# A change to a kernel

A Trainium2 kernel in raw Bass. Each change is traced through the code before it is run; then its result is given, and at the end why.

## The inputs

From the reference program:

~~~python
D_MODEL = 1024
BATCH = 1
SEQ = 256
DEPTH = 2
DEC_BATCH = 1
DEC_SEQ = 64
PAST_LEN = 128
CHUNK = 64
Q_BLOCK = 128
HEAD_DIM = 64
MIX_WIDTH = D_MODEL
H_MEM = 4
MEM_WIDTH = H_MEM * HEAD_DIM
SELF_WIDTH = MIX_WIDTH - MEM_WIDTH
H_A = SELF_WIDTH // (2 * HEAD_DIM)
H_B = SELF_WIDTH // HEAD_DIM
N_MEM = 256
N_BUCKETS = 32
REL_MAX_DIST = 128
D_FF = ((8 * D_MODEL // 3 + 127) // 128) * 128
N_A = DEPTH // 2
N_B = DEPTH - N_A
EPS = 1e-6
NEG_INF = -1e30
SCALE = HEAD_DIM ** -0.5
kernel_name = 'yoco_diff_fox_streaming_step'
~~~

The reference program's inputs, by name, type and shape:

~~~text
x_prompt: float32 [1, 256, 1024]
x_sample: float32 [1, 64, 1024]
mem_prompt: float32 [1, 256, 1024]
cache_a_k: float32 [1, 1, 128, 6, 2, 64]
cache_a_v: float32 [1, 1, 128, 6, 128]
cache_b_k: float32 [1, 128, 12, 64]
cache_b_v: float32 [1, 128, 12, 64]
cache_b_logf: float32 [1, 128, 12]
cache_mem_k: float32 [2, 1, 256, 4, 64]
cache_mem_v: float32 [2, 1, 256, 4, 64]
rel_table: float32 [32, 6]
g_ffn1: float32 [2, 1024]
w_ffn1_in: float32 [2, 1024, 5632]
w_ffn1_out: float32 [2, 2816, 1024]
g_attn: float32 [2, 1024]
g_ffn2: float32 [2, 1024]
w_ffn2_in: float32 [2, 1024, 5632]
w_ffn2_out: float32 [2, 2816, 1024]
w_out: float32 [2, 1024, 1024]
g_mem: float32 [2, 1024]
w_mkv: float32 [2, 1024, 512]
g_qm: float32 [2, 64]
g_km: float32 [2, 64]
w_in_a: float32 [1, 1024, 2560]
g_qa: float32 [1, 64]
g_ka: float32 [1, 64]
lam_q1: float32 [1, 64]
lam_k1: float32 [1, 64]
lam_q2: float32 [1, 64]
lam_k2: float32 [1, 64]
g_sub: float32 [1, 128]
w_in_b: float32 [1, 1024, 1024]
g_qb: float32 [1, 64]
g_kv: float32 [1024]
w_kv: float32 [1024, 1548]
b_f: float32 [12]
g_kb: float32 [64]
~~~

## The kernel

This version passes the check below. Parts that the changes do not touch are left out, as marked.

~~~python
import math
from contextlib import ExitStack
import concourse.bass as bass
import numpy as np
from concourse import mybir
F32 = mybir.dt.float32
F32R = mybir.dt.float32r
ALU = mybir.AluOpType
ACT = mybir.ActivationFunctionType
AX = mybir.AxisListType
P = 128
D = 1024
# ... lines 13 to 15 left out
ROWS_P, ROWS_S, PAST, N_MEM = 256, 64, 128, 256
R = ROWS_P + ROWS_S
HD = 64
H_A, H_B, H_MEM = 6, 12, 4
N_BUCKETS = 32
EPS = 1e-6
SCALE = HD ** -0.5
NEG = -1e30
LAM_INIT = 0.8 - 0.6 * math.exp(-0.3 * 0)
BLK = KD * 256
BLK_OUT = (KF // 2) * P
NREL = ROWS_P + P - 1
GAIN = {n: KD * i for i, n in enumerate(
# ... lines 29 to 36 left out
PAIR0, TILE0, XN0 = {}, {}, {}
# ... lines 38 to 48 left out
IN_MS = ("pa_q", "pb_m")
HEAD_FREE = {"mkv0": 0, "mkv1": 1, "pa_k": 2, "pa_q": 2, "pa_m": 3, "sub": 5, "kv": 6, "pb_m": 7, "pb_q": 7}
AUX0 = {"mkv0": 0}
# ... lines 52 to 60 left out
WF = KD * HD + HD
def offsets(sizes):
    at, table = 0, {}
    for name, n in sizes:
        table[name] = (at, n)
        at += n
    return table, at
EARLY_AT, EARLY = offsets([("gain", NGAIN), ("ones_d", 1), ("eps", 1), ("ident", P)])
# ... lines 69 to 81 stand in the diff
                                (512, 0, 384), (640, 1, 128), (768, 1, 256), (896, 1, 384)],
                          turned=(512, 512)))
    memory.append(dict(kind="mem_s", tile=6, q=[6, 7], segs=[(4, 0, 0, 0, 256), (4, 1, 0, 512, 256)],
                       turn=[(0, 0, 0), (128, 1, 0), (512, 0, 128), (640, 1, 128)], turned=(256, 256)))
    for t in (6, 7):
        memory.append(dict(kind="mem", tile=t, q=[t] * 4,
                           segs=[(c, c // 2, 256 * (c % 2), 256 * c, 256) for c in range(4)],
                           turn=[(0, 0, 0), (128, 1, 0), (256, 0, 128), (384, 1, 128),
# ... lines 90 to 97 left out
UNITS = [attention_units(0), attention_units(1)]
NU = len(UNITS[0])
# ... lines 100 to 102 left out
def encoder_kernel(nc, a):
    ctx = ExitStack()
    with ctx:
        def sb(name, shape, dt=F32, where=ctx):
            return where.enter_context(nc.sbuf_tensor(name, shape, dt))
        def sem(name):
            return ctx.enter_context(nc.semaphore(name))
# ... lines 110 to 120 left out
            hlo = sb("hlo", [P, KF, R], F32R, region)
        with ExitStack() as region:
            wfs = sb("wfs", [P, WF], F32R, region)
        with ExitStack() as region:
            sb("below", [P, 14 * R], F32, region)
            dec = sb("dec", [P, DEC], F32R, region)
        qk = sb("qk", [P, 14, R])
        vT = sb("vT", [P, 6, R])
        mixhi = sb("mixhi", [P, KD, R], F32R)
        mixlo = sb("mixlo", [P, KD, R], F32R)
# ... lines 131 to 139 stand in the diff
        with ExitStack() as region:
            gate = sb("gate", [P, 2, R], F32, region)
# ... lines 142 to 145 left out
            lt = sb("lt", [P, 6, 3, H_B], F32, region)
            sq = sb("sq", [P, 2, R], F32, region)
# ... lines 148 to 154 stand in the diff
        hsq_hi = sb("hsq_hi", [P, 2, R], F32R)
        hsq_lo = sb("hsq_lo", [P, 2, R], F32R)
        with ExitStack() as region:
            memhi = sb("memhi", [P, KD, N_MEM], F32R, region)
            memlo = sb("memlo", [P, KD, N_MEM], F32R, region)
        with ExitStack() as region:
            bias8 = sb("bias8", [P, H_A, 256], F32, region)
        kbT = sb("kbT", [P, 6, R])
        vrow = sb("vrow", [P, 3, 768])
        with ExitStack() as region:
# ... lines 165 to 167 left out
        ckT = sb("ckT", [P, 6, PAST])
        cv = sb("cv", [P, 768])
        kmT = sb("kmT", [P, 2, 2, N_MEM])
# ... lines 171 to 177 left out
        cmk = sb("cmk", [P, 2, N_MEM])
# ... lines 179 to 186 left out
        lam = sb("lam", [P, 4])
        nb = sb("nb", [P, 2, 5])
        sm = sb("sm", [P, 2, 5])
        rc = sb("rc", [P, 2, 5])
        lf = sb("lf", [P, 3, H_B])
        lf8 = sb("lf8", [P, 4, H_B])
        lf8_hi = sb("lf8_hi", [P, 3 * H_B + P], F32R)
# ... lines 194 to 200 stand in the diff
        def part(array, offsets, name):
            o, n = offsets[name]
            return array[:, o:o + n]
        ident, gain, ones_d, epsc = (part(early, EARLY_AT, n) for n in ("ident", "gain", "ones_d", "eps"))
        selq, selo, spread = (part(select, SELECT_AT, n) for n in ("selq", "selo", "spread"))
        causal, zero, bfb, clf = (part(late, LATE_AT, n) for n in ("causal", "zero", "bf", "clf"))
        def out_tile_of(t):
            return qk[:, t if t < 6 else t + 6, :]
        def tile_a(j):
            return qk[:, 6 + j, :] if j < 6 else qk[:, j - 6, :] if j < 12 else vT[:, j - 12, :] if j < 18 else qk[:, j - 6, :]
# ... lines 211 to 218 left out
        acc_ready = sem("acc_ready")
# ... lines 220 to 233 left out
        aux_free = sem("aux_free")
# ... lines 235 to 238 left out
        s_ready = sem("s_ready")
        s_taken = sem("s_taken")
# ... lines 241 to 246 stand in the diff
        pt_ready = sem("pt_ready")
        pt_first = sem("pt_first")
# ... lines 249 to 258 left out
        zeroed = sem("zeroed")
# ... lines 260 to 295 left out
        d_bias = sem("d_bias")
# ... lines 297 to 308 left out
        def _(sp):
# ... lines 310 to 329 left out
            for q, (k0, k1) in enumerate(START):
                own = slice(256 * k0, 256 * k1)
# ... lines 332 to 396 left out
        def _(pe):
# ... lines 398 to 452 left out
            def projection(stage, w, groups, tiles, xin=(xhi, xlo), norm_at=0, after=None, before=None, within=None):
                n0, t0, x0 = PAIR0[stage], TILE0[stage], XN0[stage]
                for j in range(tiles):
                    if before:
                        before(j)
                    pair, slot, col = j // 4, (j // 2) % 2, j % 2
# ... lines 459 to 553 left out
            def ffn_out(stage, after=None):
                n0, t0 = PAIR0[stage], TILE0[stage]
                h0 = {"out0": 0, "out1": KF, "out2": 2 * KF, "out3": 3 * KF}[stage]
                def body(i, first):
                    for q in range(2):
                        for slot in range(2):
# ... lines 560 to 570 left out
                            last.then_inc(acc_ready if slot else half_used, 1)
# ... lines 572 to 580 left out
            def attention(layer):
                units, u0 = UNITS[layer], NU * layer
                def scores(i):
                    if i >= len(units):
# ... lines 585 to 595 stand in the diff
                        if fox and n == 0:
                            pe.wait_ge(s_taken, 2 * (u - 2) + 2)
# ... lines 598 to 629 stand in the diff
                    diff = unit["kind"] == "diff"
                    for n, (at, b, to) in enumerate(unit["turn"]):
# ... lines 632 to 638 stand in the diff
                                pe.wait_ge(pads_clear, 3 * layer + min(i + 1 - 3 * layer, 3))
                            pe.wait_ge(aux_free, aux_by[layer][i])
# ... lines 641 to 655 stand in the diff
                def values(i):
                    unit, u = units[i], u0 + i
# ... lines 658 to 662 left out
                    own = slice(t * P, (t + 1) * P)
                    two = [slice(0, HD), slice(HD, P)]
                    def weights_of(lo, n, h):
# ... lines 666 to 672 left out
                    elif unit["kind"] == "mem":
                        for c in range(2):
                            for h in range(2):
                                at = (t - 6) * P + h * HD
                                last = mm(OB[two[h], 0:256], vm[:, layer, c, at:at + HD], weights_of(512 * c, 4, h),
                                          start=c == 0, stop=c == 1)
                    elif unit["kind"] == "fox":
                        for v, out, lo, n, start, stop in ((vrow[:, 0], 0, 0, 4, True, False), (vrow[:, 1], 2, 4, 2, False, True),
                                                           (cv, 4, 6, 1, True, False), (vrow[:, 2], 4, 7, 1, False, True)):
                            for h in range(2):
                                at = t * P + h * HD
# ... lines 684 to 692 left out
                def sub_rows(tiles):
                    for t in tiles:
                        if t == 0:
                            pe.wait_ge(hr_ready, HNORM["sub"][0] + 1)
                            pe.wait_ge(s_taken, 18)
# ... lines 698 to 833 left out
            V_CHUNKS = [(0, P), (P, P), (256, 64)]
# ... lines 835 to 961 left out
        def _(act):
# ... lines 963 to 1104 left out
            def attention(layer):
# ... lines 1106 to 1144 left out
                def out_copy(i):
# ... lines 1146 to 1149 left out
                    else:
                        w = R if unit["kind"] == "fox" else ROWS_P
                        dst, o = out_tile_of(unit["tile"])[:, 0:w], OB[:, 0:w]
                    nc.scalar.activation(dst, o, ACT.Copy).then_inc(o_taken, 1)
                def copy_rest(i):
                    unit, u = units[i], u0 + i
                    lo, w = 512, unit["turned"][1]
# ... lines 1157 to 1223 left out
            for q, (k0, k1) in enumerate(START):
                own = slice(256 * k0, 256 * k1)
# ... lines 1226 to 1259 left out
            nc.scalar.activation(lam[:, 2:4], lam[:, 0:2], ACT.Exp).then_inc(lam_exp, 1)
# ... lines 1261 to 1264 left out
            def before_last(j):
# ... lines 1266 to 1269 left out
                act.wait_ge(aux_free, f)
                act.wait_ge(aux_ready, f + 1)
                nc.scalar.activation(vrow[0:64, 2, 0:512], aux[f % 2][0:64, 0:512], ACT.Copy).then_inc(aux_free, 1)
            projection("pa", R, [("pa_k", 0), ("pa_q", 6), ("pa_m", 18)], 20, tile_a, {7: "pa_k", 13: "pa_q"}, True,
                       before=before_last)
# ... lines 1275 to 1280 left out
            act.wait_ge(acc_ready, TILE0["kv"])
# ... lines 1282 to 1284 left out
            for k in range(KD):
                if k == 4:
                    act.wait_ge(acc_ready, TILE0["kv"] + 12)
                input_hi(x[:, k, :], xhi[:, k, :], "ffn1_1", k)
            split_hi(1, PAIR0["in2"], BLK, acc_ready, TILE0["in2"])
            def tail_kv():
                act.wait_ge(lf_step, 1)
                nc.scalar.preload_act_table_set("natural_log_exp_and_others")
                nc.scalar.activation(lt[:, 1], lt[:, 0], ACT.Exp, scale=-1.0).then_inc(lf_act, 1)
# ... lines 1294 to 1297 left out
            ffn_in("in2", lambda i: tail_kv() if i == 1 else None)
            ffn_out("out2", "attn_1", "pb")
# ... lines 1300 to 1306 stand in the diff
                    nc.scalar.activation(dec[0:H_B, lo:lo + w], aux[f % 2][0:H_B, 0:w], ACT.Copy
                                         ).then_inc(dec_hi, 1)
# ... lines 1309 to 1315 left out
        def _(dve):
            tt, stt, ts = nc.vector.tensor_tensor, nc.vector.scalar_tensor_tensor, nc.vector.tensor_scalar
            chain = [0]
            def link(ins):
                ins.then_inc(dve_chain, 1)
                chain[0] += 1
                dve.wait_ge(dve_chain, chain[0])
# ... lines 1323 to 1328 left out
            def split_half(stage, q):
                slot, half = q // 2, slice(q % 2 * BLK // 2, (q % 2 + 1) * BLK // 2)
# ... lines 1331 to 1345 left out
            def row_norm(stage, w):
                v, half = newton(MS[:, 0:w], P, w, (rt0, rt1, rt2))
                stt(out=r[:, 0:w], in0=v, scalar=-3.0, in1=half, op0=ALU.add, op1=ALU.mult).then_inc(r_ready, 1)
                dve.wait_ge(r_ready, NORM[stage] + 1)
            def head_root(hn, w, tmp=(rt0, rt1, rt2)):
                src = MS if hn in IN_MS else HS
                v, half = newton(src[0:64, 0:w], 64, w, tmp)
                val = tmp[0]
                stt(out=val[0:64, 0:w], in0=v, scalar=-3.0, in1=half, op0=ALU.add, op1=ALU.mult)
                link(stt(out=rs[0:64, 0:w], in0=v, scalar=-3.0, in1=half, op0=ALU.add, op1=ALU.mult))
                tt(rs[32:64, 0:w], val[32:64, 0:w], f32(rs[32:64, 0:w]), ALU.subtract).then_inc(hr_ready, 1)
            def head_scale(hn, f0, dst, g, w, tiles=None):
                for n, j in enumerate(range(HNORM[hn][1]) if tiles is None else tiles):
# ... lines 1359 to 1371 stand in the diff
            def take_values(f0, tiles, chunks, dst):
                f = f0
                for c, (_, n) in enumerate(chunks):
                    for v0 in range(0, tiles, 4):
                        m = min(4, tiles - v0) * P
                        take_slot(f, dst(c)[0:n, v0 * P:v0 * P + m], n, 0, m)
                        f += 1
                return f
# ... lines 1380 to 1388 stand in the diff
            def inputs_lo(stage, gname, src, w, lo=xlo, hi=xhi, tiles=range(KD)):
                for k in tiles:
                    dve.wait_ge(xn_hi, XN0[stage] + k + 1)
                    input_lo(src(k), GAIN[gname] + k, k, w, lo, hi)
            def projection(stage, w, tiles, dst, roots_at, late_split=False, after=None, early_split=False,
# ... lines 1394 to 1402 left out
                for j in range(tiles):
                    pair, slot, col = j // 4, (j // 2) % 2, j % 2
                    if before:
                        before(j)
                    dve.wait_ge(acc_ready, t0 + j + 1)
                    tt(dst(j), banks[(t0 + j) % 4][:, 0:w], r[:, 0:w],
                       ALU.mult).then_inc(acc_free, 1)
# ... lines 1410 to 1419 left out
            def ffn_in(stage, after=None, within=None):
# ... lines 1421 to 1424 left out
                def body(i, size, at=None):
                    spare = stage == "in0" and isinstance(i, int) and i == 1
                    for c in range(2):
                        dve.wait_ge(acc_ready, t0 + 4 * i + c + 1)
                        tt(gate[:, c, :], banks[4 + c if spare else c][:, 0:R], r[:], ALU.mult).then_inc(acc_free, 1)
# ... lines 1430 to 1455 left out
            def ffn_out(stage, gname, xn, after=None):
                n0, t0 = PAIR0[stage], TILE0[stage]
                def body(i, size):
                    for q in range(2):
# ... lines 1460 to 1465 left out
                        stt(out=xd, in0=banks[q][:, 0:R].unsqueeze(1), scalar=0.5, in1=xd,
                            op0=ALU.mult, op1=ALU.add).then_inc(acc_free, 1)
# ... lines 1468 to 1486 left out
            def mix_out(stage, layer, gname, xn):
                n0, t0 = PAIR0[stage], TILE0[stage]
                for j in range(8):
                    pair, slot, col = j // 4, (j // 2) % 2, j % 2
                    for q in (0, 1) if j == 0 else () if j == 1 else (j,):
                        dve.wait_ge(acc_ready, t0 + q + 1)
                        tt(x[:, q, :], banks[(t0 + q) % 4][:, 0:R], x[:, q, :], ALU.add).then_inc(acc_free, 1)
# ... lines 1494 to 1499 left out
            def attention(layer):
                units, u0 = UNITS[layer], NU * layer
                def maxima(i, bank):
                    if i >= len(units):
                        return
                    unit, u = units[i], u0 + i
                    if bank == 0 and u >= 3:
                        dve.wait_ge(pt_ready, u - 2)
                    dve.wait_ge(s_ready, 2 * u + bank + 1)
                    for n, (c, b, at, to, keys) in enumerate(unit["segs"]):
# ... lines 1510 to 1523 stand in the diff
                    if i >= len(units):
                        return
                    unit, u = units[i], u0 + i
                    own = [n for n, seg in enumerate(unit["segs"]) if seg[1] == bank]
                    n0, n1 = own[0], own[-1] + 1
                    dve.wait_ge(exp_done, 2 * u + bank + 1)
                    last = nc.vector.reciprocal(rc[:, u % 2, n0:n1], sm[:, u % 2, n0:n1])
                    if (unit["kind"] == "diff" or bank == 1) and not scaled:
                        last.then_inc(rc_ready, 1)
                        return
                    link(last)
                    for n in own:
                        _, _, _, at, keys = unit["segs"][n]
# ... lines 1537 to 1542 stand in the diff
                    n = len(unit["segs"])
                    nc.vector.reciprocal(rc[:, u % 2, 0:n], sm[:, u % 2, 0:n]).then_inc(rc_ready, 1)
                    dve.wait_ge(rc_ready, u + 4)
                    for n, (_, bank, _, at, keys) in enumerate(unit["segs"]):
                        if bank == 0:
                            v = ew[u % 3][:, at:at + keys]
                            last = ts(v, v, rc[:, u % 2, n:n + 1], None, ALU.mult)
                    last.then_inc(w_first, 1)
                def copy_second(i):
                    unit, u = units[i], u0 + i
# ... lines 1553 to 1555 left out
                    if unit["kind"] == "diff":
                        dst, src = pt[:, u % 2, 256:512], aux[1][:, 0:256]
                    else:
                        w = unit["turned"][1]
                        dst, src = pt[:, u % 2, 512:512 + w], aux[1][:, 0:w]
                    nc.vector.tensor_copy(dst, src).then_inc(pt_second, 1)
                def out_tile(i):
# ... lines 1563 to 1565 left out
                    if unit["kind"] == "mem_s":
                        dst, o = qk[:, 12:14, ROWS_P:R], OB[:, 0:P].rearrange("p (c r) -> p c r", c=2)
                    else:
                        w = R if unit["kind"] in ("fox", "diff") else ROWS_P
                        dst, o = out_tile_of(t)[:, 0:w], OB[:, 0:w]
                    nc.vector.tensor_copy(dst, o).then_inc(o_taken, 1)
                def sub_scale(tiles):
                    for t in tiles:
                        dve.wait_ge(sub_row, t + 1)
                        o = out_tile_of(t)
                        stt(out=o, in0=o, scalar=gsub[:, 0:1], in1=banks[ROW_BANK[t]][:, 0:R],
                            op0=ALU.mult, op1=ALU.mult).then_inc(sub_scaled, 1)
# ... lines 1578 to 1581 left out
                    invert(0, 0)
                    invert(0, 1)
# ... lines 1584 to 1590 stand in the diff
                        if i < 8:
                            copy_second(i)
                        invert(i + 1, 0)
# ... lines 1594 to 1603 stand in the diff
                        if i != 7:
                            out_tile(i)
                        if i == 8:
                            sub_scale(range(6))
                            for t in (4, 5):
                                dve.wait_ge(sub_hi, t + 1)
                                tt(mixlo[:, t, :], out_tile_of(t), f32(mixhi[:, t, :]), ALU.subtract).then_inc(sub_rest, 1)
                        if i == 1:
                            head_root("pa_m", R)
# ... lines 1613 to 1660 left out
            for q, (k0, k1) in enumerate(START):
                own = slice(256 * k0, 256 * k1)
# ... lines 1663 to 1688 left out
            def hgain(name):
                return gain[:, HGAIN[name]:HGAIN[name] + 1]
            def memory_in(i):
                if i == 0:
                    inputs_lo("mkv0", "mem0", lambda k: memt[:, k, :], N_MEM, memlo, memhi)
                if i == 1:
                    dve.wait_ge(trel_ready, 1)
                    ts(trel[:], HS[0:H_A, 0:NREL + 1], 1.0 / SCALE, None, ALU.mult).then_inc(bias_in, 1)
                if i == 2:
# ... lines 1698 to 1700 left out
                    nc.vector.tensor_reduce(lam[:, 0:2], lamt[:], AX.X, ALU.add).then_inc(lam_sum, 1)
# ... lines 1702 to 1705 left out
            def left_mkv(d):
# ... lines 1707 to 1714 left out
                else:
                    head_scale(st, AUX0[st] + 2, lambda j: kmT[:, layer, j, :], lambda j: hgain(f"km{layer}"), N_MEM)
                if d == 1:
                    head_root("mkv1", N_MEM)
                if d == 2:
                    nc.vector.memset(vrow[64:128, 2, :], 0.0)
                    dve.wait_ge(lam_exp, 1)
# ... lines 1722 to 1731 stand in the diff
            maxima_a, inverse_a, attention_a = attention(0)
            maxima_b, inverse_b, attention_b = attention(1)
            def after_pa(j):
                if 11 <= j < 14:
# ... lines 1736 to 1744 stand in the diff
                        take_slot(AUX0["pa_v"] + c, vrow[:, c, 0:512], P, 0, 512)
            def before_last(j):
# ... lines 1747 to 1750 left out
                dve.wait_ge(aux_free, f + 3)
                dve.wait_ge(aux_ready, f + 4)
                nc.vector.tensor_copy(vrow[:, 0:2, 512:768], aux[(f + 3) % 2][:, 0:512].rearrange("p (c v) -> p c v", c=2)
                                      ).then_inc(aux_free, 1)
            projection("pa", R, 20, tile_a, {8: "pa_k", 14: "pa_q"}, True, after_pa, before=before_last)
# ... lines 1756 to 1760 left out
            low = slice(32, 32 + H_B)
# ... lines 1762 to 1772 left out
            tt(zT, zT, r[0:H_B, :], ALU.mult).then_inc(aux_free, 1)
            def tail_kv(i, j):
# ... lines 1775 to 1780 left out
                if i == 1 and j == 3:
# ... lines 1782 to 1785 left out
                    last.then_inc(aux_free, 1)
# ... lines 1787 to 1816 left out
            def decays_lo(j):
                if j != 3:
                    return
                for q, (lo, w) in enumerate(((0, 384), (384, 448))):
                    f = AUX0["dec"] + q
                    dve.wait_ge(dec_hi, q + 1)
                    tt(dec[32:32 + H_B, lo:lo + w], aux[f % 2][0:H_B, 0:w], f32(dec[0:H_B, lo:lo + w]), ALU.subtract
                       ).then_inc(aux_free, 1)
# ... lines 1825 to 1839 left out
        def _(pool):
# ... lines 1841 to 1852 left out
            def head_squares_lo(hn, src, w, written, count, tiles=None):
                for j in range(HNORM[hn][1]) if tiles is None else tiles:
# ... lines 1855 to 1858 left out
                    nc.gpsimd.tensor_tensor(hsq[:, 0:w], src(j), src(j), ALU.mult).then_inc(hsq_raw, 1)
                    pool.wait_ge(hsq_raw, s + 1)
                    if s >= 2:
                        pool.wait_ge(hstat, s - 1)
                    pool.wait_ge(hsq_ready, s + 1)
# ... lines 1864 to 1871 stand in the diff
                units, u0 = UNITS[layer], NU * layer
                def normalise(i):
                    if i >= len(units):
                        return
                    unit, u = units[i], u0 + i
# ... lines 1877 to 1890 stand in the diff
                    pool.wait_ge(rc_ready, u + (7 if layer == 0 else 5 if i == 0 else 4))
                    for n, (_, b, _, at, keys) in enumerate(unit["segs"]):
                        if b == 1:
                            v = ew[u % 3][:, at:at + keys]
                            last = nc.gpsimd.tensor_scalar(v, v, rc[:, u % 2, n:n + 1], None, ALU.mult)
                    last.then_inc(w_second, 1)
                def out_lo(i):
                    unit, u = units[i], u0 + i
                    t = unit["tile"]
                    if unit["kind"] == "diff":
                        return
                    pool.wait_ge(mix_hi, 3 * layer + i - (6 if layer == 0 else 0) + 1)
                    if unit["kind"] == "mem_s":
                        nc.gpsimd.tensor_tensor(mixlo[:, 6:8, ROWS_P:R], qk[:, 12:14, ROWS_P:R],
                                                mixhi[:, 6:8, ROWS_P:R].bitcast(F32), ALU.subtract).then_inc(mix_lo, 1)
                    else:
                        w = R if unit["kind"] == "fox" else ROWS_P
                        nc.gpsimd.tensor_tensor(mixlo[:, t, 0:w], out_tile_of(t)[:, 0:w],
                                                mixhi[:, t, 0:w].bitcast(F32), ALU.subtract).then_inc(mix_lo, 1)
                def sub_tiles_lo(tiles):
                    for t in tiles:
                        pool.wait_ge(sub_hi, t + 1)
# ... lines 1913 to 1924 stand in the diff
                            head_squares_lo("sub", out_tile_of, R, o_taken, lambda j: j + 1, [i])
                        if i >= 1:
                            out_lo(i - 1)
                    out_lo(len(units) - 1)
                    sub_tiles_lo(range(4))
                def run_memory_first():
                    for i in range(len(units)):
                        if 3 <= i < 6:
                            pool.wait_ge(pt_ready, u0 + i - 2)
                            clear_pads((u0 + i) % 3)
# ... lines 1935 to 1944 left out
            for dst, src in const_loads:
                pool.dma_start(dst[:], src).then_inc(d_const, 16)
            add_squares(1, N_MEM)
            pool.wait_ge(bias_in, 1)
            for p in range(0, 64, 8):
                pool.dma_start(scratch[p:p + 8].rearrange("p h x -> h p x"),
                               trel[:].unsqueeze(1).broadcast_to([H_A, 8, NREL + 1])).then_inc(d_scratch, 16)
                pool.wait_ge(acc_ready, 14 + p // 4)
            head_squares_lo("mkv0", lambda j: kmT[:, 0, j, :], N_MEM, acc_free, lambda j: TILE0["mkv0"] + j + 1)
# ... lines 1954 to 1965 stand in the diff
            attention(0)()
            add_squares(3, R)
            add_squares(4, R)
            head_squares_lo("kv", lambda j: kbT[:, j, :], R, acc_free, lambda j: TILE0["kv"] + j + 1)
# ... lines 1970 to 1972 left out
            pool.wait_ge(acc_ready, TILE0["pb"])
            nc.gpsimd.memset(dec[:].bitcast(F32), 0.0).then_inc(zeroed, 1)
            head_squares_lo("pb_m", lambda j: qk[:, 6 + j, :], R, acc_free, lambda j: TILE0["pb"] + j + 1)
# ... lines 1976 to 1981 left out
def _t5_bucket(rel):
    half = N_BUCKETS // 2
# ... lines 1984 to 1989 left out
def _constants():
# ... lines 1991 to 1995 left out
    def turn(first, middle, keys):
# ... lines 1997 to 2018 left out
def _layout(i):
# ... lines 2020 to 2032 left out
    for at in (0, 32):
# ... lines 2034 to 2043 left out
    heads = [a["g_qa"][0], a["g_ka"][0], a["g_qm"][0], a["g_qm"][1], a["g_km"][0], a["g_km"][1],
# ... lines 2045 to 2061 left out
def kernel(**inputs):
# ... lines 2063 to 2073 left out
    prompt, sample = slice(0, ROWS_P), slice(ROWS_P, R)
    def rows(t, part, *shape):
# ... lines 2076 to 2084 left out
~~~

## The check

Each version is built for the chip and then run in the instruction-level simulator with its race detector on. The run must end, and the outputs must be finite and agree with the reference within bounds. A version can fail by a data race, a semaphore race, a deadlock, NaN or inf, wrong values, a read of memory that it has not written, or a refusal by the build. The simulator fills memory that was never written with NaN and refuses most reads of bytes that still belong to an earlier tile.

## Change 1, to the kernel above

~~~diff
--- before.py
+++ after.py
@@ -69,13 +69,14 @@
 SELECT_AT, SELECT = offsets([("selq", 14 + P), ("selo", 15 + P), ("spread", 8 * P)])
 LATE_AT, LATE = offsets([("causal", 256), ("zero", 1), ("bf", H_B), ("clf", H_B)])
 CHUNKED = [(0, 0, 0, 0, 64), (1, 0, 64, 128, 128), (2, 0, 192, 256, 192), (3, 1, 0, 512, 256), (4, 1, 256, 768, 192)]
+SQUARE = [(0, 0, 0, 0, 128), (1, 0, 128, 128, 256), (0, 1, 0, 384, 128), (1, 1, 128, 512, 256), (2, 1, 384, 768, 192)]
+SHARE = 96
 def attention_units(layer):
     heads, memory = [], []
     for t in range(6):
         if layer == 0:
-            heads.append(dict(kind="diff", tile=t, q=[t] * 5, segs=CHUNKED,
-                              turn=[(0, 0, 0), (128, 1, 64), (256, 2, 128), (384, 2, 256),
-                                    (512, 3, 192), (640, 3, 320), (768, 4, 384), (896, 4, 448)]))
+            heads.append(dict(kind="diff", tile=t, q=[t] * 5, segs=SQUARE,
+                              turn=[(0, 0, 0), (128, 0, 128), (256, 0, 256), (768, 1, 384), (896, 1, 448)]))
             continue
         heads.append(dict(kind="fox", tile=t, q=[t] * 5, segs=CHUNKED,
                           turn=[(0, 0, 0), (128, 0, 128), (256, 0, 256), (384, 1, 0),
@@ -131,9 +132,8 @@
         with ExitStack() as region:
             sb("beneath", [P, 8 * R], F32, region)
             memt = sb("memt", [P, KD, N_MEM], F32, region)
-        with ExitStack() as region:
-            sb("under", [P, 4 * 640], F32, region)
-        qz = sb("qz", [P, 8, 5, P])
+        bias_s = sb("bias_s", [P, H_A, 192])
+        sb("above", [P, 5120 - H_A * 192])
         rt0, rt1, rt2 = sb("rt0", [P, R]), sb("rt1", [P, R]), sb("rt2", [P, R])
         with ExitStack() as region:
             turns = sb("turns", [P, DEC + DEC_HI], F32R, region)
@@ -148,7 +148,7 @@
             wf = sb("wf", [P, WF], F32, region)
         pt = sb("pt", [P, 2, EW])
         ew0 = sb("ew0", [P, EW])
-        dg = sb("dg", [P, 2, 5, HD])
+        dg = sb("dg", [P, 2, HD])
         idd = sb("idd", [P, HD])
         hsq = sb("hsq", [P, R])
         ew = [ew0[:], ew12[:, 0], ew12[:, 1]]
@@ -194,7 +194,9 @@
         lf8_lo = sb("lf8_lo", [P, 3 * H_B + P], F32R)
         zT = qk[0:H_B, 13, :]
         scratch = nc.dram_tensor("bias_scratch", [64, H_A, NREL + 1], F32, kind="Internal").ap()
-        banks = [ctx.enter_context(nc.psum_tensor(f"bank{i}", [P, 512], F32)) for i in range(6)]
+        pairs = [ctx.enter_context(nc.psum_tensor(f"pair{i}", [P, 1024], F32)) for i in range(2)]
+        banks = [pairs[i // 2][:, 512 * (i % 2):512 * (i % 2) + 512] for i in range(4)]
+        banks += [ctx.enter_context(nc.psum_tensor(f"bank{i}", [P, 512], F32)) for i in (4, 5)]
         aux = [banks[4], banks[5]]
         OB = ctx.enter_context(nc.psum_tensor("outs", [P, 1024], F32))
         MS, HS = OB[:, 0:512], OB[:, 512:1024]
@@ -241,6 +243,8 @@
         exp_done = sem("exp_done")
         rc_ready = sem("rc_ready")
         w_ready = sem("w_ready")
+        second_scaled = sem("second_scaled")
+        w_joined = sem("w_joined")
         w_first = sem("w_first")
         pads_clear = sem("pads_clear")
         w_second = sem("w_second")
@@ -585,11 +589,13 @@
                         return
                     unit, u = units[i], u0 + i
                     pair = banks[2 * (i % 2):2 * (i % 2) + 2]
+                    if unit["kind"] == "diff":
+                        square_scores(unit["tile"], pair, i, u)
+                        return
                     last_of = {seg[1]: n for n, seg in enumerate(unit["segs"])}
                     for n, (c, b, at, _, keys) in enumerate(unit["segs"]):
                         first = n == 0 or unit["segs"][n - 1][1] != b
-                        qt, out = unit["q"][n], pair[b][:, at:at + keys]
-                        stationary = qz[:, qt, c, :]
+                        qt = unit["q"][n]
                         fox = unit["kind"] == "fox"
                         if first and i >= 2 and not fox:
                             pe.wait_ge(s_taken, 2 * (u - 2) + b + 1)
@@ -598,32 +604,36 @@
                             for bank, lo, w in ((0, 0, 384), (1, 384, 448)):
                                 mm(pair[bank][:, 0:w], pair_of(unit["tile"]), dec[:, lo:lo + w], start=True, stop=False)
                         t = unit["tile"]
-                        if layer:
-                            for h in range(2):
-                                own = slice(HD * h, HD * h + HD)
-                                q = qk[own, qt, 64 * c:64 * c + 64]
-                                if fox:
-                                    keyed = [(kbT[own, t, 0:keys], 0)] if c < 4 else [
-                                        (ckT[own, t, :], 0), (kbT[own, t, ROWS_P:R], PAST)]
-                                elif unit["kind"] == "mem":
-                                    keyed = [(kmT[own, layer, t - 6, :], 0)]
-                                else:
-                                    keyed = [(cmk[own, qt - 6, :], 0)]
-                                for k, to in keyed:
-                                    last = mm(pair[b][own, at + to:at + to + k.shape[-1]], q, k, start=not fox,
-                                              stop=not fox or last_of[b] == n and to == keyed[-1][1])
-                        elif unit["kind"] == "mem":
-                            last = mm(out, stationary, kmT[:, layer, t - 6, :], start=True, stop=True)
-                        elif unit["kind"] == "mem_s":
-                            last = mm(out, stationary, cmk[:, qt - 6, :], start=True, stop=True)
-                        else:
-                            k = qk[:, 6 + t, :]
-                            if c < 4:
-                                last = mm(out, stationary, k[:, 0:keys], start=True, stop=True)
+                        for h in range(2):
+                            own = slice(HD * h, HD * h + HD)
+                            q = qk[own, qt if layer else qt + 6, 64 * c:64 * c + 64]
+                            if fox:
+                                keyed = [(kbT[own, t, 0:keys], 0)] if c < 4 else [
+                                    (ckT[own, t, :], 0), (kbT[own, t, ROWS_P:R], PAST)]
+                            elif unit["kind"] == "mem":
+                                keyed = [(kmT[own, layer, t - 6, :], 0)]
                             else:
-                                mm(out[:, 0:PAST], stationary, ckT[:, t, :], start=True, stop=True)
-                                last = mm(out[:, PAST:keys], stationary, k[:, ROWS_P:R], start=True, stop=True)
+                                keyed = [(cmk[own, qt - 6, :], 0)]
+                            for k, to in keyed:
+                                last = mm(pair[b][own, at + to:at + to + k.shape[-1]], q, k, start=not fox,
+                                          stop=not fox or last_of[b] == n and to == keyed[-1][1])
                         if last_of[b] == n:
+                            last.then_inc(s_ready, 1)
+                def square_scores(t, pair, i, u):
+                    if i >= 2:
+                        pe.wait_ge(s_taken, 2 * (u - 2) + 2)
+                    own = [slice(0, HD), slice(HD, P)]
+                    for at, rows, keys in ((0, slice(0, P), P), (P, slice(P, 2 * P), 2 * P)):
+                        for h in range(2):
+                            mm(pair[h][:, at:at + keys], qk[own[h], t, rows], qk[own[h], 6 + t, 0:keys],
+                               start=True, stop=True)
+                    sample = slice(ROWS_P, R)
+                    for b, at, keyed in ((0, 384, lambda o: ckT[o, t, 0:SHARE]), (1, 384, lambda o: ckT[o, t, SHARE:PAST]),
+                                         (1, 384 + PAST - SHARE, lambda o: qk[o, 6 + t, sample])):
+                        for o in own:
+                            k = keyed(o)
+                            last = mm(pair[b][o, at:at + k.shape[-1]], qk[o, t, sample], k, start=True, stop=True)
+                        if at != 384 or b == 0:
                             last.then_inc(s_ready, 1)
                 def turns_of(i):
                     unit, u = units[i], u0 + i
@@ -632,7 +642,7 @@
                         half = len(unit["turn"]) // 2
                         if n == 0:
                             if diff:
-                                pe.wait_ge(w_ready, 2 * u + 1)
+                                pe.wait_ge(w_joined, u + 1)
                             else:
                                 pe.wait_ge(w_first, u - 5)
                             if layer == 0 or i >= 3:
@@ -641,15 +651,16 @@
                             if u >= 1:
                                 pe.wait_ge(pt_first, u)
                                 pe.wait_ge(pt_second, u)
-                        if n == half:
-                            if diff:
-                                pe.wait_ge(w_ready, 2 * u + 2)
-                            else:
-                                pe.wait_ge(w_second, u - 5)
+                        if n == half and not diff:
+                            pe.wait_ge(w_second, u - 5)
                         rows = ew[u % 3][:, at:at + P]
-                        if diff:
-                            last = mm(aux[to // 256][:, to % 256:to % 256 + HD], rows, dg[:, u % 2, b, :],
+                        if diff and b == 1:
+                            if n == 3:
+                                pe.wait_ge(w_ready, u + 1)
+                            last = mm(aux[to // 256][:, to % 256:to % 256 + HD], rows, dg[:, u % 2, :],
                                       start=True, stop=True)
+                        elif diff:
+                            last = nc.tensor.transpose(aux[to // 256][:, to % 256:to % 256 + P], rows, ident[:])
                         else:
                             last = nc.tensor.transpose(aux[b][:, to:to + P], rows, ident[:])
                     last.then_inc(pt_ready, 1)
@@ -1300,7 +1311,7 @@
             def decays_hi(j):
                 if j != 2:
                     return
-                act.wait_ge(zeroed, 2)
+                act.wait_ge(zeroed, 1)
                 for q, (lo, w) in enumerate(((0, 384), (384, 448))):
                     f = AUX0["dec"] + q
                     act.wait_ge(aux_ready, f + 1)
@@ -1359,13 +1370,6 @@
                     dve.wait_ge(aux_ready, f0 + n + 1)
                     stt(out=dst(j), in0=dst(j), scalar=g(j), in1=aux[(f0 + n) % 2][:, 0:w],
                         op0=ALU.mult, op1=ALU.mult).then_inc(aux_free, 1)
-            def query_blocks(src, t, g, scale, used=aux_free):
-                for e in range(2):
-                    half = slice(HD * e, HD * e + HD)
-                    last = stt(out=qz[half, t, :, HD * e:HD * e + HD],
-                               in0=src[half, :].rearrange("p (c r) -> p c r", c=5), scalar=g[half, :],
-                               in1=scale[half, 0:R].rearrange("p (c r) -> p c r", c=5), op0=ALU.mult, op1=ALU.mult)
-                last.then_inc(used, 1)
             def take_slot(f, dst, n, at, w):
                 dve.wait_ge(aux_ready, f + 1)
                 nc.vector.tensor_copy(dst, aux[f % 2][0:n, at:at + w]).then_inc(aux_free, 1)
@@ -1380,9 +1384,9 @@
             def query_scale(t, name, scale, used):
                 stt(out=qk[:, t, :], in0=qk[:, t, :], scalar=hgain(name), in1=scale[:, 0:R], op0=ALU.mult, op1=ALU.mult
                     ).then_inc(used, 1)
-            def query_tile(f, src, t, name):
+            def query_tile(f, t, name):
                 dve.wait_ge(aux_ready, f + 1)
-                query_blocks(src, t, hgain(name), aux[f % 2])
+                query_scale(t, name, aux[f % 2], aux_free)
             def input_lo(src, at, k, w, lo=xlo, hi=xhi):
                 stt(out=lo[:, k, 0:w], in0=src, scalar=gain[:, at:at + 1], in1=f32(hi[:, k, 0:w]),
                     op0=ALU.mult, op1=ALU.subtract).then_inc(xn_lo, 1)
@@ -1510,14 +1514,19 @@
                         if b != bank:
                             continue
                         low = 192 - 64 * (c if c < 4 else 2)
-                        if unit["kind"] == "diff":
-                            add = bias8[:, unit["tile"], low:low + keys]
+                        out, scores = ew[u % 3][:, to:to + keys], banks[2 * (i % 2) + b][:, at:min(at + keys, 512)]
+                        if unit["kind"] == "diff" and c == 2:
+                            add = bias_s[:, unit["tile"], :].rearrange("p (b k) -> p b k", b=2)
+                            out = out.rearrange("p (b k) -> p b k", b=2)
+                            scores = pairs[i % 2][:].rearrange("p (b k) -> p b k", b=2)[:, :, at:at + SHARE]
+                        elif unit["kind"] == "diff":
+                            add = bias8[:, unit["tile"], 128 - 128 * c:128 - 128 * c + keys]
                         elif unit["kind"] == "fox":
                             add = causal[:, low:low + keys]
                         else:
                             add = zero[:, 0:1].broadcast_to([P, keys])
                         last = nc.vector.tensor_tensor_reduce(
-                            out=ew[u % 3][:, to:to + keys], in0=banks[2 * (i % 2) + b][:, at:at + keys], in1=add,
+                            out=out, in0=scores, in1=add,
                             scale=-SCALE, scalar=-NEG, op0=ALU.add, op1=ALU.min, accum_out=nb[:, u % 2, n:n + 1])
                     last.then_inc(s_taken, 1)
                 def invert(i, bank, scaled=False):
@@ -1537,6 +1546,16 @@
                         v = ew[u % 3][:, at:at + keys]
                         last = ts(v, v, rc[:, u % 2, n:n + 1], None, ALU.mult)
                     last.then_inc(w_second if scaled else w_first, 1)
+                def join(i):
+                    if i >= len(units) or units[i]["kind"] != "diff":
+                        return
+                    u = u0 + i
+                    dve.wait_ge(second_scaled, u + 1)
+                    for n, at, w in ((0, 0, P), (1, P, 2 * P)):
+                        v = ew[u % 3][:, at:at + w]
+                        last = stt(out=v, in0=v, scalar=rc[:, u % 2, n:n + 1], in1=ew[u % 3][:, 384 + at:384 + at + w],
+                                   op0=ALU.mult, op1=ALU.add)
+                    last.then_inc(w_joined, 1)
                 def invert_both(i):
                     unit, u = units[i], u0 + i
                     dve.wait_ge(exp_done, 2 * u + 2)
@@ -1584,7 +1603,8 @@
                 def run_heads_first():
                     f = AUX0["pa_v"]
                     take_slot(f + 4, vrow[0:64, 2, 512:768], 64, 0, 256)
-                    query_tile(AUX0["pa_q4"], qk[:, 4, :], 4, "qa")
+                    query_tile(AUX0["pa_q4"], 4, "qa")
+                    join(0)
                     maxima(1, 0)
                     maxima(1, 1)
                     for i in range(len(units)):
@@ -1594,10 +1614,11 @@
                         maxima(i + 2, 0)
                         invert(i + 1, 1, i in (6, 7))
                         if i == 0:
-                            query_tile(AUX0["pa_q4"] + 1, qk[:, 5, :], 5, "qa")
+                            query_tile(AUX0["pa_q4"] + 1, 5, "qa")
                         if i in (2, 3):
-                            query_tile(AUX0["pa_m"] + i - 2, qk[:, 10 + i, :], 4 + i, "qm0")
+                            query_tile(AUX0["pa_m"] + i - 2, 10 + i, "qm0")
                         maxima(i + 2, 1)
+                        join(i + 1)
                         if i == 7:
                             out_tile(7)
                             head_root("sub", R)
@@ -1722,10 +1743,12 @@
                     link(tt(lam[:, 0:1], lam[:, 3:4], lam[:, 2:3], ALU.subtract))
                     link(nc.vector.memset(lam[0:64, 1:2], 1.0))
                     link(ts(lam[64:128, 1:2], lam[64:128, 0:1], LAM_INIT, None, ALU.subtract))
+                    link(ts(lam[:, 0:1], lam[:, 0:1], LAM_INIT, None, ALU.subtract))
                     link(ts(gsub[:], gain[:, HGAIN["sub"]:HGAIN["sub"] + 1], 1.0 - LAM_INIT, None, ALU.mult))
                     ts(lf8[:, 3, :], clf[:], 1.0 / SCALE, None, ALU.mult)
                 if d == 3:
-                    dve.wait_ge(d_bias, 32)
+                    dve.wait_ge(d_bias, 64)
+                    link(nc.vector.memset(bias8[0:64, :, 192:256], NEG / SCALE))
             ffn_out("out0", "attn_0", "pa", left_mkv)
             link(tt(idd[:], ident[:, 0:HD], ident[:, HD:P], ALU.add))
             link(ts(idd[:], idd[:], lam[:, 1:2], None, ALU.mult))
@@ -1736,9 +1759,8 @@
                     head_scale("pa_k", AUX0["pa_k"] + 2 * j - 22, lambda k: qk[:, 6 + k, :], lambda k: hgain("ka"), R,
                                [2 * j - 22, 2 * j - 21])
                 if 16 <= j < 18:
-                    dve.wait_ge(zeroed, 1)
                     for q in (2 * j - 32, 2 * j - 31):
-                        query_tile(AUX0["pa_q"] + q, qk[:, q, :], q, "qa")
+                        query_tile(AUX0["pa_q"] + q, q, "qa")
                 if j == 18:
                     maxima_a()
                     for c in range(2):
@@ -1864,8 +1886,8 @@
                     nc.gpsimd.tensor_tensor(hsq_lo[:, s % 2, 0:w], hsq[:, 0:w],
                                             hsq_hi[:, s % 2, 0:w].bitcast(F32), ALU.subtract
                                             ).then_inc(hlo_ready, 1)
-            def clear_pads(n):
-                for lo in (64, 448, 960):
+            def clear_pads(n, pads=(64, 448, 960)):
+                for lo in pads:
                     last = nc.gpsimd.memset(ew[n][:, lo:lo + 64], 0.0)
                 last.then_inc(pads_clear, 1)
             def attention(layer):
@@ -1877,14 +1899,13 @@
                     if unit["kind"] == "diff":
                         if u >= 2:
                             pool.wait_ge(pt_ready, u - 1)
-                        for bank in range(2):
-                            own = [n for n, seg in enumerate(unit["segs"]) if seg[1] == bank]
-                            n0, n1 = own[0], own[-1] + 1
-                            pool.wait_ge(rc_ready, 2 * u + bank + 1)
-                            nc.gpsimd.tensor_tensor(
-                                dg[:, u % 2, n0:n1], idd[:].unsqueeze(1).broadcast_to([P, n1 - n0, HD]),
-                                rc[:, u % 2, n0:n1].unsqueeze(2).broadcast_to([P, n1 - n0, HD]), ALU.mult
-                                ).then_inc(w_ready, 1)
+                        pool.wait_ge(rc_ready, 2 * u + 2)
+                        for n, at, w in ((2, 384, P), (3, 512, 2 * P)):
+                            v = ew[u % 3][:, at:at + w]
+                            last = nc.gpsimd.tensor_scalar(v, v, rc[:, u % 2, n:n + 1], lam[:, 0:1], ALU.mult, ALU.mult)
+                        last.then_inc(second_scaled, 1)
+                        nc.gpsimd.tensor_scalar(dg[:, u % 2, :], idd[:], rc[:, u % 2, 4:5], None, ALU.mult
+                                                ).then_inc(w_ready, 1)
                         return
                     if i in ((1, 8) if layer else (7, 8)):
                         return
@@ -1913,12 +1934,12 @@
                         nc.gpsimd.tensor_tensor(mixlo[:, t, :], out_tile_of(t), mixhi[:, t, :].bitcast(F32),
                                                 ALU.subtract).then_inc(sub_lo, 1)
                 def run_heads_first():
-                    clear_pads(0)
+                    clear_pads(0, (960,))
                     normalise(0)
                     head_squares_lo("pa_m", lambda j: qk[:, 12 + j, :], R, acc_free, lambda j: TILE0["pa"] + 18 + j + 1, [1])
                     pool.wait_ge(acc_ready, TILE0["pa"] + 20)
-                    clear_pads(1)
-                    clear_pads(2)
+                    clear_pads(1, (960,))
+                    clear_pads(2, (960,))
                     for i in range(len(units)):
                         normalise(i + 1)
                         if i < 6:
@@ -1954,12 +1975,12 @@
             head_squares_lo("mkv1", lambda j: kmT[:, 1, j, :], N_MEM, acc_free, lambda j: TILE0["mkv1"] + j + 1)
             pool.wait_ge(d_scratch, 128)
             row = H_A * (NREL + 1)
-            shifted = bass.AP(scratch.tensor, 63, [[row - 1, 64], [NREL + 1, H_A], [1, 256]])
             for half in range(2):
-                pool.dma_start(bias8[64 * half:64 * half + 64], shifted).then_inc(d_bias, 16)
+                own = slice(64 * half, 64 * half + 64)
+                for dst, first, w in ((bias8, 127 - 64 * half, 256), (bias_s, 127, 192)):
+                    pool.dma_start(dst[own], bass.AP(scratch.tensor, first, [[row - 1, 64], [NREL + 1, H_A], [1, w]])
+                                   ).then_inc(d_bias, 16)
             add_squares(2, R)
-            pool.wait_ge(acc_ready, TILE0["pa"])
-            nc.gpsimd.memset(qz[:], 0.0).then_inc(zeroed, 1)
             head_squares_lo("pa_k", lambda j: qk[:, 6 + j, :], R, acc_free, lambda j: TILE0["pa"] + j + 1)
             head_squares_lo("pa_q", lambda j: qk[:, j, :], R, acc_free, lambda j: TILE0["pa"] + 6 + j + 1)
             head_squares_lo("pa_m", lambda j: qk[:, 12 + j, :], R, acc_free, lambda j: TILE0["pa"] + 18 + j + 1, [0])
~~~

### Trace

1. Hunks in order.
 - `SQUARE`, `SHARE`, and a five-entry `turn` list for diff units.
 - `qz` and `under` go; `bias_s` and the filler `above` come. `dg` shrinks.
 - `banks` 0 to 3 become halves of two `pairs` tensors.
 - New semaphores `second_scaled`, `w_joined`.
 - PE: `square_scores`, layer 0 memory scores straight from `qk`, and turns gated by `w_joined`/`w_ready`.
 - `zeroed` threshold becomes 1.
 - DVE: `query_blocks` removed, in-place `query_scale`, new bias operands, `join`, an extra `lam` step, `d_bias` 64 and a `bias8` memset.
 - Pool: pads argument, new `normalise`, four bias DMAs, no `qz` memset.

2. Space. Old `qz` was 8*5*128 = 5120 floats. The new pair is 6*192 = 1152 plus 5120-1152, again 5120, so later addresses hold until `dg`, which shrinks by 512 floats. Does `bias_s` overlap live `memt`? `beneath` takes 8*320 = 2560 floats and `memt` follows it. `bias_s` ends at 1152, below `memt`.

3. PSUM. Two [P,1024] tensors are 4 KiB each, `bank4` and `bank5` 2 KiB each, `outs` 4 KiB: 16 KiB in all. Each 512-column half is one bank, so no matmul output crosses a bank.

4. `square_scores`, unit 0. Bank h gets columns 0:128 (rows 0:128, 128 keys) and 128:384 (rows 128:256, 256 keys). The sample puts past keys 0:96 at bank 0 384:480, past 96:128 at bank 1 384:416, and 64 new keys at bank 1 416:480. Increments: `at=384,b=0` gives one, `at=384,b=1` none, `at=416` one. Two per unit agrees with `s_ready >= 2*u+bank+1`.
 Can row tiles collide? h=0 stays in bank 0 and h=1 in bank 1 for the square part. The sample for o=64:128 then writes bank 0's upper quadrants, after the preceding h=1 matmul on its own row tile. The Trainium skill's PSUM page warns that simultaneous writes by different row tiles of one tiling mode into one bank and quadrant raise an error. Here the square matmul takes 64 rows by 128 columns and the sample one 64 by 64, likely not one tiling mode. The overlap looks avoided, though not by a semaphore; some risk stays.

5. Is bank 0 released too early? Segment 4 of bank 1's maxima reads both banks. Diff units wait `2*(u-2)+2`, which is enough. Unit 6 (mem_s) waits `2*4+1 = 9` for bank 0, while unit 4's second maxima still reads bank 0. The PE loop is left out. `join(3)` is issued in DVE trip 2 after `maxima(4,1)`, and `turns_of(3)` waits `w_joined >= 4`. DVE is strict FIFO, and any order that turns unit 3 before scoring unit 6 has bank 0 drained. The same holds for unit 7 through `join(4)`. It closes on that order.

6. Maxima operands. Segment 4: `out` 768:960 as (2,96), `scores` from `pairs[i % 2]` as (2,96), `bias_s` as (2,96). One PSUM input, one SBUF input. Key order is past 0:96, then past 96:128 and new 64, which matches `bias_s`.

7. Bias indices. The old chunk read index 63-p+192-64c+k = 255+k-q. The new `bias8` row p' reads 127-p'+x. For c=1, q=128+p' and x=k: 255+k-q. For c=0, x=128+k: 255-p'+k. Largest index is 127+255 = 382, inside NREL+1 = 384. For p'<64 and x>=192 the index is at least 256, a future key, so the memset to `NEG / SCALE` masks correctly. For p'>=64 the maximum is 318, as in the old reads. The sample: 127-p+x, as the old 63+64. Four DMAs of 16 meet 64, and the memset follows that wait.

8. Turns and `pt`. The old map put rows 0:256 of keys 0:128 at 0:256, rows 128:256 of keys 128:256 at 256:384, and the sample at 384 and 448. The new turns are 0→0, 128→128, 256→256, then 768→384 and 896→448. Same layout. Columns 960:1024 are cleared by `clear_pads(n, (960,))`, one increment each, so the `pads_clear` counts stand. Layer 1 calls with all three pads.

9. Combination. Pool turns segments 2 and 3 into e1*rc*`lam[:,0]`. `lam[:,0]` is first the exponential difference, copied less `LAM_INIT` into the lower half of `lam[:,1]`, and only then itself reduced, so both carry minus lambda. `join` adds e0*rc0 to the product at 384+at: 0→384, 128→512. The sample uses `idd` times `rc[4]`. The values agree.

10. Orders. Pool waits `rc_ready >= 2u+2`, after DVE's `exp_done >= 2u+2`. `join` waits `second_scaled`, so it sees Pool's writes and, through `rc_ready`, its own reciprocals. PE waits `w_joined` before the transposes and `w_ready >= u+1` before the first `dg` matmul. `dg` reuse waits `pt_ready >= u-1`. `rc` reuse: `copy_second` in DVE's earlier trip follows the turns that needed `w_ready`. Segment `ew` reuse waits `pt_ready >= u-2`.

11. Deadlock? In DVE trip i, `join(i+1)` needs Pool's `normalise(i+1)`, issued after Pool's squares of tile i-1, which need `o_taken >= i`. That is `out_tile(i-1)` in DVE trip i-1, earlier than the join. Before trip 0: `join(0)` needs `normalise(0)`, which Pool reaches before pa_m's second square. Trip 5: `join(6)` returns, being a memory unit. ACT's order of squares is left out; no printed line puts a later DVE result ahead of them.

12. Queries. `query_tile` writes qk 0..5 and 12, 13 with one `aux_free` each, as before. Memory scores read `qt+6` = 12, 13. Outputs land in those tiles only after their own scores; mem_s writes columns 256:320, while the mem units read 0:256. `zeroed` now has `dec`'s memset as its first increment, matching threshold 1.

13. Weighing. No printed line yields a certain fault. The riskiest new access is segment 4's read across both banks; it is closed by `2 * (u - 2) + 2` for diff units and by `w_joined` before unit 6. What remains uncertain is the row-tile spacing and the hidden PE and ACT loops. The forecast is a pass.

Verdict before the run: it passes the check (chance of passing: 77 in 100).

### Result

The version read memory that it had not written, or went out of bounds.

~~~text
RuntimeError: Attempt to read data for sbuf tensor hlo (id: 18) accessed memory that's potentially conflicting with
  - bias_s (line 108, 
~~~

## Trying a fix

The message, cut after `bias_s`, says a read of `hlo` met bytes of `bias_s`. Step 2 checked only `memt`. `bias_s` starts where `qz` did: `qk`, `vT`, `mixhi`, `mixlo` put that at 14*320 + 6*320 + 2*8*320 = 11520 floats from `qk`. With KF = 22 and an equal high part before `hlo`, both likely, `hlo` ends at 14080, so `bias_s` (1152 floats) lies inside it. The `qz` memset waited for `TILE0["pa"]`; the change fills `bias_s` without that wait, while out0 still reads `hlo`. The `bias_s` loads need the old wait. `d_bias` 64 inside out0 would then deadlock, so they need their own semaphore, awaited before `maxima_a()`. Moving `bias_s` beyond `memt` would need space not known to exist.

~~~diff
--- before.py
+++ after.py
@@ -299,4 +299,5 @@
         d_scratch = sem("d_scratch")
         d_bias = sem("d_bias")
+        d_bias_s = sem("d_bias_s")
         d_out = sem("d_out")
         const_loads = [(select, a["select"]), (late, a["late"]), (hot, a["hot"]), (table, a["table"]),
@@ -1748,5 +1749,5 @@
                     ts(lf8[:, 3, :], clf[:], 1.0 / SCALE, None, ALU.mult)
                 if d == 3:
-                    dve.wait_ge(d_bias, 64)
+                    dve.wait_ge(d_bias, 32)
                     link(nc.vector.memset(bias8[0:64, :, 192:256], NEG / SCALE))
             ffn_out("out0", "attn_0", "pa", left_mkv)
@@ -1763,4 +1764,5 @@
                         query_tile(AUX0["pa_q"] + q, q, "qa")
                 if j == 18:
+                    dve.wait_ge(d_bias_s, 32)
                     maxima_a()
                     for c in range(2):
@@ -1978,8 +1980,12 @@
             for half in range(2):
                 own = slice(64 * half, 64 * half + 64)
-                for dst, first, w in ((bias8, 127 - 64 * half, 256), (bias_s, 127, 192)):
-                    pool.dma_start(dst[own], bass.AP(scratch.tensor, first, [[row - 1, 64], [NREL + 1, H_A], [1, w]])
-                                   ).then_inc(d_bias, 16)
+                pool.dma_start(bias8[own], bass.AP(scratch.tensor, 127 - 64 * half,
+                                                   [[row - 1, 64], [NREL + 1, H_A], [1, 256]])).then_inc(d_bias, 16)
             add_squares(2, R)
+            pool.wait_ge(acc_ready, TILE0["pa"])
+            for half in range(2):
+                own = slice(64 * half, 64 * half + 64)
+                pool.dma_start(bias_s[own], bass.AP(scratch.tensor, 127,
+                                                    [[row - 1, 64], [NREL + 1, H_A], [1, 192]])).then_inc(d_bias_s, 16)
             head_squares_lo("pa_k", lambda j: qk[:, 6 + j, :], R, acc_free, lambda j: TILE0["pa"] + j + 1)
             head_squares_lo("pa_q", lambda j: qk[:, j, :], R, acc_free, lambda j: TILE0["pa"] + 6 + j + 1)
~~~

The `bias_s` loads now follow the same `acc_ready` wait that guarded the `qz` memset over these bytes, so out0 has read `hlo` before they land. `bias8` keeps its old count of 32, and two loads of 16 meet `d_bias_s` 32 before the first use. Pool waits where it waited before, so no new cycle is visible. The main risk is a second fault in the new layer 0 attention, which the run had not reached. Chance of passing: 77 in 100.

The patched version failed with a data race.

~~~text
RaceCondition: Single-core race (core 0)
WRITE(idd) without proper synchronization with prior op READ(sq) which is Pool instruction #44, but this WRITE is only synchronized with Pool instructions through #42.
Prior Instruction I-9908 :  PL TensorTensor wait:S[ssum_step]>=23 out=[dt.float32@ssum_set:[[320, 128], [1, 320]]] in=[dt.float32@ssum_set:[[320, 128], [1, 320]], dt.float32@sq_set+320:[[640, 128], [1, 320]]] op=AluOpType.add  update:S[ssum_step]++1
Current Instruction I-8471 : DVE TensorTensor out=[dt.float32@idd_set:[[64, 128], [1, 64]]] in=[dt.float32@early_set+83:[[211, 128], [1, 64]], dt.float32@early_set+147:[[211, 128], [1, 64]]] op=AluOpType.add  update:S[dve_chain]++1
~~~

### A second try, on top of the first

The first fault is gone from the message; one that it hid now shows. Pool's TensorTensor still reads the second half of `sq` (`sq_set+320`) when DVE writes `idd` by adding the halves of `ident`. DVE is known to be past Pool instruction 42 only, not 44. Two names meet because `sq` lies in a region under the later tensors. From `pt`, `idd` began at 2*1024 + 1024 + 2*5*64 = 3712 floats; with `dg` as `[P, 2, HD]` it begins at 3200. `sq` likely reaches past 3200 but not 3712. Step 2 noted that `dg` shrinks and followed nothing behind it. `hsq` moved too. A filler of 512 floats behind `dg` restores both addresses; a semaphore for `idd` alone would leave the shifted `hsq` unchecked.

~~~diff
--- before.py
+++ after.py
@@ -150,4 +150,5 @@
         ew0 = sb("ew0", [P, EW])
         dg = sb("dg", [P, 2, HD])
+        sb("beside", [P, 8 * HD])
         idd = sb("idd", [P, HD])
         hsq = sb("hsq", [P, R])
~~~

The filler is 8*64 = 512 floats, exactly what `dg` gave up, so `idd`, `hsq` and all later tensors return to the addresses of the passing kernel, and the space total is the old one. The shorter `dg` stays inside its old bytes, written by Pool as before. What remains open is layer 0 attention: scores, `join` and the reads across two banks, which the stopped run had not reached. Chance of passing: 77 in 100.

The patched version passed the check.

The run confirms both repairs together; it was not run on a chip, and neither hunk was tested alone in a passing run. The wait cures the early load; the filler gives back the 512 floats saved. That `d_bias` 64 "would then deadlock" is a guess: the point of out0 at which `left_mkv` runs is left out. The messages show that the bytes meet; the end of `hlo` at 14080 and the reach of `sq` rest on left-out lines.

## Why change 1 failed

Bytes shared by two tensors may be refilled only after the earlier tenant's last use, and program order on one engine orders nothing on another. The Trainium skill's architecture page says that the engines run in parallel and synchronize only through semaphores. Before the change, the `acc_ready` wait ahead of the `qz` memset protected the first bytes, and the larger `dg` kept `idd` clear of `sq`. A chip would likely feed bias values into the product.

The trace in hindsight. Step 2 went wrong. It asked only "Does `bias_s` overlap live `memt`?" and took 5120 equal floats as safe. It did not ask who uses the bytes under `memt`, although `beneath` reserves 8*R there and `hlo` is printed as `[P, KF, R]`.

Step 12 treated the removal of the `qz` memset as a semaphore count only, and step 7 checked the DMA's indices, not when it lands. Comparing the two moments of first write would have pointed at the fault.

Step 2 also noted that `dg` shrinks and did not follow the shift of what comes after; the second run shows that this was a fault of its own.

Step 4 discussed the upper quadrants of bank 0 but not bank 1, where a sample matmul of row tile 0 follows the square one of row tile 1. The patched version leaves `square_scores` unchanged. Step 13 named segment 4's read as the riskiest new access, so neither address fault was weighed.

To carry over. When a buffer takes over the address of a removed one in overlaid SBUF regions, or moves because a tensor before it shrank, compare its first and last use with those of every tenant of its new bytes. An equal total size shows only that later addresses hold.
